# A change to a kernel

A Trainium2 kernel in raw Bass. Each change is traced through the code before it is run; then its result is given, and at the end why.

## The inputs

From the reference program:

~~~python
D_MODEL = 1024
BATCH = 1
SEQ = 256
DEPTH = 2
A_HEADS = 4
A_DK = 128
A_DV = 128
A_KD = A_HEADS * A_DK
A_WIDTH = A_HEADS * A_DV
A_CHUNK = 64
B_Q_HEADS = 8
B_KV_HEADS = 2
B_HEAD_DIM = 64
B_WIDTH = B_Q_HEADS * B_HEAD_DIM
B_KV_WIDTH = B_KV_HEADS * B_HEAD_DIM
WINDOW = 128
ROPE_DIM = B_HEAD_DIM // 4
ROPE_THETA = 500000.0
AB_IN_WIDTH = 2 * A_KD + 2 * A_WIDTH + B_WIDTH + 2 * B_KV_WIDTH
AB_OUT_WIDTH = A_WIDTH + B_WIDTH
POOL_WINDOWS = (2, 4, 8, 16)
POOL_GROUPS = 4
POOL_GROUP = D_MODEL // POOL_GROUPS
D_FF = 2816
CONV_WIDTH = 3
N_EVEN = (DEPTH + 1) // 2
N_ODD = DEPTH // 2
ALPHA = (2.0 * DEPTH) ** 0.25
BETA = (8.0 * DEPTH) ** -0.25
LN_EPS = 1e-5
RMS_EPS = 1e-6
F32 = jnp.float32
GRID_W = 64
CTX_LEN = 256
H_M = 4
DH_M = 128
M_W = H_M * DH_M
H_A = 8
H_KV = 2
DH_A = 64
A_Q = H_A * DH_A
A_KV = H_KV * DH_A
GQA_GROUP = H_A // H_KV
WIN_BLOCK = 128
ROPE_THETA_2 = 10000.0
AB_WIDTHS = (M_W, M_W, M_W, M_W, 4 * H_M, A_Q, A_KV, A_KV)
MIX_W = M_W + A_Q
H_C = 4
def setup_inputs(seed=0):
    out = dict(first_inputs(seed))
    for name, value in second_inputs(seed + 1).items():
        if name != "x":
            out[name + "_2"] = value
    return out
def setup_inputs(seed=0):
    import zlib
    import numpy as np
    out = dict(_drawn_inputs(seed))
    spreads = {}
    factors = {'ada_b': 2.78,
     'hgrn_norm_g': 8.0,
     'attn_sinks': 8.0,
     'pool_scale': 8.0,
     'ffn_conv_b': 8.0,
     'b_mod_2': 6.262,
     'ab_norm_w_2': 8.0,
     'ab_sink_2': 8.0,
     'gla_gate_up_2': 3.499,
     'gla_gate_b_2': 2.741,
     'gla_norm_w_2': 8.0,
     'peer_wq_2': 7.605,
     'peer_keys_2': 7.685,
     'peer_u_2': 8.0,
     'peer_v_2': 7.586}
    for name, (base, spread) in spreads.items():
        noise = np.random.default_rng([zlib.crc32(name.encode()), seed]).standard_normal(out[name].shape)
        drawn = base * np.exp(spread * noise) if base else spread * noise
        out[name] = __import__('jax').numpy.asarray(drawn.astype(out[name].dtype))
    for name, factor in factors.items():
        out[name] = (out[name] * factor).astype(out[name].dtype)
    return out
~~~

## The kernel

This version passes the check below. Parts that the changes do not touch are left out, as marked.

~~~python
from contextlib import ExitStack
import numpy as np
import concourse.bass as bass
from concourse import mybir
from concourse.alu_op_type import AluOpType as ALU
ACT = mybir.ActivationFunctionType
AX = mybir.AxisListType
F32 = mybir.dt.float32
I32 = mybir.dt.int32
U32 = mybir.dt.uint32
BF16 = mybir.dt.bfloat16
F32R = mybir.dt.float32r
P = 128
D = 1024
KD = D // P
T = 256
NT = T // P
H = 4
D_FF = 2816
KF = D_FF // P
LEVELS = 7
A_HEADS, A_DIM, GQA = 8, 64, 4
N_KEYS, PEER_H, TOPK = 128, 8, 16
POOL_WINDOWS = (2, 4, 8, 16)
ALPHA = float((2.0 * 2) ** 0.25)
# ... lines 26 to 32 left out
    def __init__(self, nc, name):
        self.nc, self.name, self.ctx, self.sems = nc, name, ExitStack(), []
# ... lines 35 to 40 left out
    def sb(self, name, shape, dt=F32):
        return self.ctx.enter_context(self.nc.sbuf_tensor(f"{self.name}_{name}", shape, dt))[:]
    def ps(self, name, shape):
        return self.ctx.enter_context(self.nc.psum_tensor(f"{self.name}_{name}", shape, F32))[:]
    def sem(self, name):
        s = self.nc.alloc_semaphore(f"{self.name}_{name}")
        self.sems.append(s)
        return s
class Steps:
    def __init__(self, eng, sem):
        self.eng, self.sem, self.n = eng, sem, 0
    def done(self, ins):
        ins.then_inc(self.sem, 1)
        self.n = self.n + 1
    def wait(self):
        self.eng.wait_ge(self.sem, self.n)
    def link(self, ins):
        self.done(ins)
        self.wait()
# ... lines 60 to 78 left out
            def _(sp):
                for dst, src in pairs:
                    sp.dma_start(dst, src).then_inc(s_loaded, 16)
                sp.wait_ge(s_loaded, 16 * len(pairs))
def products(nc, out, lhs, rhs, start, stop):
    for n, (a, b) in enumerate(((lhs[0], rhs[0]), (lhs[0], rhs[1]), (lhs[1], rhs[0]))):
        ins = nc.tensor.matmul(out, a, b, start=start and n == 0, stop=stop and n == 2, skip_group_check=True)
# ... lines 86 to 90 left out
        s_hi = st.sem("hi")
# ... lines 92 to 94 left out
            def _(sp):
                ahead.start(sp)
            @block.scalar
            def _(act):
                for k in range(chunks):
                    nc.scalar.activation(pair[0][:, k], src[:, k], ACT.Copy).then_inc(s_hi, 1)
            @block.vector
            def _(dve):
                for k in range(chunks):
                    dve.wait_ge(s_hi, k + 1)
                    nc.vector.tensor_tensor(pair[1][:, k], src[:, k], pair[0][:, k].bitcast(F32), ALU.subtract)
class Ahead:
    def __init__(self, nc, st, name, weights, kc=KD, raw=None):
        self.weights = weights
        self.pieces = 1 if kc <= KD else 2
        self.width = kc // self.pieces * P
        self.raw = st.sb(name + "_raw", [P, 4, self.width]) if raw is None else raw
        self.s_loaded = [st.sem(f"{name}_loaded{r}") for r in range(4)]
    def fetch(self, sp, m, bank, s_lo):
        for i in range(self.pieces):
            slot = bank * self.pieces + i
            if s_lo is not None:
                sp.wait_ge(s_lo, m * self.pieces + i - 3)
            src = self.weights[bass.ds(m, 1), :, i * self.width:(i + 1) * self.width].rearrange("a p c -> p (a c)")
            sp.dma_start(self.raw[:, slot, :], src).then_inc(self.s_loaded[slot], 16)
# ... lines 120 to 128 stand in the diff
        ahead = weights if started else Ahead(nc, st, "own", weights, kc)
        raw = ahead.raw
        w = st.sb("hi", [P, 4, width * P], F32R), st.sb("lo", [P, 4, width * P], F32R)
        acc = st.ps("acc", [P, banks, 512])
        s_loaded = ahead.s_loaded
        s_hi, s_lo, s_used, s_taken, s_extra = (st.sem(n) for n in ("hi", "lo", "used", "taken", "extra"))
        with nc.Block() as block:
            @block.sync
            def _(sp):
# ... lines 138 to 141 left out
                for dst, src in loads:
                    sp.dma_start(dst, src).then_inc(s_extra, 16)
                if loads:
# ... lines 145 to 157 stand in the diff
                def body(m, bank, turn):
                    pe.wait_ge(s_taken, m + 1)
                    for i in range(pieces):
                        pe.wait_ge(s_lo, m * pieces + i + 1)
# ... lines 162 to 165 left out
                        ins.then_inc(s_used, 1)
# ... lines 167 to 173 stand in the diff
                        slot = bank * pieces + i
                        act.wait_ge(s_loaded[slot], turn * 16 + 16)
                        act.wait_ge(s_used, m * pieces + i + 1)
                        nc.scalar.activation(w[0][:, slot, :], raw[:, slot, :], ACT.Copy).then_inc(s_hi, 1)
                def body(m, bank, turn):
                    hi(m + lead, (bank + lead) % banks, turn + (bank + lead) // banks)
                    take(m, bank, turn)
# ... lines 181 to 186 stand in the diff
                for n, evacuate in segments:
# ... lines 188 to 191 left out
                    first += n
# ... lines 193 to 206 stand in the diff
        tiles = t // P
# ... lines 208 to 210 left out
        w = st.sb("hi", [P, 4, n], F32R), st.sb("lo", [P, 4, n], F32R)
        acc = st.ps("acc", [P, tiles * len(groups), 512])
        s_loaded = [st.sem(f"loaded{r}") for r in range(4)]
        s_hi, s_lo, s_used = st.sem("hi"), st.sem("lo"), st.sem("used")
        with nc.Block() as block:
            @block.sync
            def _(sp):
                for k in range(KD):
                    if k >= 4:
                        sp.wait_ge(s_lo, k - 3)
                    sp.dma_start(raw[:, k % 4, :], weights[k]).then_inc(s_loaded[k % 4], 16)
            @block.vector
            def _(dve):
                for k in range(KD):
                    dve.wait_ge(s_hi, k + 1)
                    nc.vector.tensor_tensor(w[1][:, k % 4, :], raw[:, k % 4, :], w[0][:, k % 4, :].bitcast(F32),
                                            ALU.subtract).then_inc(s_lo, 1)
# ... lines 228 to 247 left out
def modulate(nc, name, h, pair, x, mods, shift, cols, ahead=None):
    with Stage(nc, name) as st:
        s_h, s_hi = st.sem("h"), st.sem("hi")
        n = len(cols)
        with nc.Block() as block:
            if ahead:
                @block.sync
                def _(sp):
                    ahead.start(sp)
            @block.vector
            def _(dve):
                for k in range(KD):
                    for i, c in enumerate(cols):
                        half = slice(i * T, (i + 1) * T)
                        nc.vector.tensor_scalar(h[:, k, half], x[:, k, half], mods[:, shift + KD + k, c:c + 1],
                                                mods[:, shift + k, c:c + 1], ALU.mult, ALU.add).then_inc(s_h, 1)
                for k in range(KD):
                    dve.wait_ge(s_hi, k + 1)
# ... lines 266 to 268 left out
            def _(act):
# ... lines 270 to 288 stand in the diff
                    ins = nc.tensor.matmul(ps_var[:, 0:t], mean_of_d, sq[:, k, :], start=(k == 0), stop=(k == KD - 1))
                ins.then_inc(s_var, 1)
# ... lines 291 to 319 stand in the diff
    half = KD // 2
    with Stage(nc, name) as st:
        act_c = st.sb("act_c", [P, KD, n])
        wt = st.sb("weights", [P, 4, half, 512])
        part_sum, pick = st.sb("part_sum", [P, 2, n, 512]), st.sb("pick", [P, n, n])
        rows = st.sb("rows", [n, groups, 512])
        acc = st.ps("acc", [P, 4, 512])
        cols = st.ps("cols", [P, 6 * KD, n])
        s_loaded = [st.sem(f"loaded{r}") for r in range(4)]
        s_silu, s_used, s_row, s_cols, s_bias, s_pick, s_term, s_summed, s_joined = (
            st.sem(k) for k in ("silu", "used", "row", "cols", "bias", "pick", "term", "summed", "joined"))
# ... lines 331 to 361 left out
            def _(act):
                nc.scalar.activation(act_c[:], c, ACT.Silu).then_inc(s_silu, 1)
                for g in range(groups):
                    act.wait_ge(s_joined, g + 1)
                    nc.scalar.activation(rows[:, g, :], acc[0:n, g % 2, :], ACT.Copy).then_inc(s_row, 1)
# ... lines 367 to 396 left out
class Conditioning:
# ... lines 398 to 400 left out
        self.nc, self.weights, self.bias, self.mods, self.ident, self.n = nc, weights, bias, mods, ident, c.shape[2]
# ... lines 402 to 404 left out
        self.acc, self.cols = acc, cols
        self.s_loaded = [st.sem(f"{name}_loaded{r}") for r in range(self.RING)]
        self.s_silu, self.s_used, self.s_row, self.s_cols, self.s_added = (
            st.sem(f"{name}_{k}") for k in ("silu", "used", "row", "cols", "added"))
# ... lines 409 to 420 left out
    def multiply(self, pe, u):
# ... lines 422 to 430 left out
        ins.then_inc(self.s_used, 1)
# ... lines 432 to 437 left out
    def finish(self, dve):
        nc = self.nc
        dve.wait_ge(self.s_cols, self.GROUPS)
        nc.vector.tensor_tensor(self.mods[:], self.cols, bcast(self.bias, self.n), ALU.add).then_inc(self.s_added, 1)
# ... lines 442 to 448 stand in the diff
        with Stage(nc, name + "_up") as up:
            hidden = up.sb("hidden", [P, KF, T])
            raw, s_loaded = up_ahead.raw, up_ahead.s_loaded
            w = up.sb("hi", [P, 4, KD * P], F32R), up.sb("lo", [P, 4, KD * P], F32R)
            acc = up.ps("acc", [P, 4, 512])
            ubuf = up.sb("u", [P, 2, T + 2])
            cbuf, sbuf = up.sb("c", [P, 2, T]), up.sb("s", [P, 2, T])
            s_hi, s_lo, s_summed, s_taken, s_zero = (up.sem(n) for n in ("hi", "lo", "summed", "taken", "zero"))
            s_u, s_tap, s_silu, s_hidden, s_hidden_hi = (up.sem(n) for n in ("u", "tap", "silu", "hidden", "hidden_hi"))
            with nc.Block() as block:
                @block.sync
                def _(sp):
                    each_chunk(sp, 4, 2 * KF - 4, 4, lambda m, slot, turn: up_ahead.fetch(sp, m, slot, s_lo))
                    down_ahead.start(sp)
# ... lines 463 to 477 left out
                    def hi(m, slot, turn):
                        act.wait_ge(s_loaded[slot], turn * 16 + 16)
                        act.wait_ge(s_summed, m + 1)
                        nc.scalar.activation(w[0][:, slot, :], raw[:, slot, :], ACT.Copy).then_inc(s_hi, 1)
# ... lines 482 to 497 left out
                    def body(f, slot, turn):
                        finish(f, slot % 2)
                        taps(f + 1, (slot + 1) % 2, turn * 2 + (slot + 1) // 2)
# ... lines 501 to 509 left out
                def _(dve):
                    nc.vector.memset(ubuf[:], 0.0).then_inc(s_zero, 1)
                    dve.sem_inc(s_tap, 6)
                    def lo(m, slot):
                        dve.wait_ge(s_hi, m + 1)
                        nc.vector.tensor_tensor(w[1][:, slot, :], raw[:, slot, :], w[0][:, slot, :].bitcast(F32),
                                                ALU.subtract).then_inc(s_lo, 1)
# ... lines 517 to 541 left out
                    with dve.Fori(1, KF // 2 - 1) as i:
                        for b in range(2):
                            body(i * 2 + b, b, i)
# ... lines 545 to 551 stand in the diff
        qd, kd = st.sb("qd", [P, 2, H, T]), st.sb("kd", [P, 2, H, T])
        near, far, exp_near, exp_far = (st.sb(n, [P, H, T]) for n in ("near", "far", "exp_near", "exp_far"))
        zeros = st.sb("zeros", [P, T])
        acc = st.ps("acc", [P, 2, H * NT, P])
        ctx_acc = st.ps("ctx_acc", [P, 2, H, T]) if ctx else None
        s_init, s_ready, s_scored, s_kept, s_exp, s_grown = (
            st.sem(n) for n in ("init", "ready", "scored", "kept", "exp", "grown"))
# ... lines 559 to 674 left out
def weighted_values(nc, name, v, width, at, off, out, ctx=None):
    with Stage(nc, name) as st:
        chunks = H * width // P
        acc = st.ps("acc", [P, chunks, T])
# ... lines 679 to 698 left out
            def _(act):
                for c in range(chunks):
                    act.wait_ge(s_summed, c // 2 * 2 + 2)
                    nc.scalar.activation(out[:, c, :], acc[:, c, :], ACT.Copy)
# ... lines 703 to 707 left out
        sq, rstd = st.sb("sq", [P, 2, t]), st.sb("rstd", [P, heads, t])
        acc = st.ps("acc", [P, heads, t])
        s_squared, s_mean, s_step, s_root, s_weighted = (st.sem(n) for n in ("squared", "mean", "step", "root", "weighted"))
        with nc.Block() as block:
            @block.scalar
            def _(act):
                for c in range(chunks):
                    if c >= 2:
                        act.wait_ge(s_mean, c - 1)
                    nc.scalar.activation(sq[:, c % 2, :], o[:, c, :], ACT.Square).then_inc(s_squared, 1)
                act.wait_ge(s_step, 2 * heads)
                nc.scalar.activation(rstd[:], rstd[:], ACT.Sqrt).then_inc(s_root, 1)
            @block.tensor
            def _(pe):
                for c in range(chunks):
                    pe.wait_ge(s_squared, c + 1)
                    nc.tensor.matmul(acc[:, c // per_head, :], mean_of_p, sq[:, c % 2, :], start=(c % per_head == 0),
                                     stop=(c % per_head == per_head - 1)).then_inc(s_mean, 1)
# ... lines 726 to 742 left out
        acc = st.ps("acc", [P, chunks + 1, T])
# ... lines 744 to 747 left out
            def _(pe):
                for c in range(chunks):
                    nc.tensor.matmul(acc[:, c, :], perm_t, qk[:, c, :], start=True, stop=True).then_inc(s_perm, 1)
# ... lines 751 to 761 left out
        s_step = st.sem("step")
# ... lines 763 to 778 left out
            def _(act):
                act.wait_ge(s_step, 12)
                nc.scalar.activation(sin, ang[:], ACT.Sin)
                nc.scalar.activation(cos, cosine[:], ACT.Sin)
def attention(nc, name, tiles, sinks, o, ident):
    with Stage(nc, name) as st:
        pair = 2
# ... lines 786 to 792 left out
        (s_scores, s_step, s_arg, s_exp, s_turned, s_pt, s_values, s_div, s_o, s_back, s_out) = (
            st.sem(n) for n in ("scores", "step", "arg", "exp", "turned", "pt", "values", "div", "o", "back", "out"))
# ... lines 795 to 799 left out
        with nc.Block() as block:
# ... lines 801 to 885 left out
            def _(act):
# ... lines 887 to 898 left out
                def copy(n):
# ... lines 900 to 903 left out
                    nc.scalar.activation(pt[:, n % 2, :, 0:len(vs), :], turned[:, :, 0:len(vs), :], ACT.Copy).then_inc(s_pt, 1)
                def store_tile(n):
                    if n % per_tile == per_tile - 1:
                        act.wait_ge(s_back, n + 1)
                        nc.scalar.activation(o[:, :, tiles[items[n][0]][4]], back[:], ACT.Copy).then_inc(s_out, 1)
                for n in steps:
# ... lines 910 to 916 stand in the diff
        w = st.sb("w", [P, KD, 2, P])
        inv_count = st.sb("inv_count", [P, len(POOL_WINDOWS), T])
        gs = st.sb("gs", [P, KD])
        acc = st.ps("acc", [P, KD, T])
        s_counts, s_loaded, s_step, s_summed = st.sem("counts"), st.sem("loaded"), st.sem("step"), st.sem("summed")
        with nc.Block() as block:
            @block.sync
            def _(sp):
                sp.dma_start(inv_count[:], inv_count_dram).then_inc(s_counts, 16)
                sp.dma_start(w[:], w_pool).then_inc(s_loaded, 16)
            @block.vector
            def _(dve):
# ... lines 929 to 935 left out
                for g, window in enumerate(POOL_WINDOWS):
# ... lines 937 to 942 left out
                    step.link(nc.vector.tensor_tensor(h[:, own, :], src[:, own, pad:], h[:, own, :], ALU.subtract))
# ... lines 944 to 951 stand in the diff
                pe.wait_ge(s_step, 4 + 3 * len(POOL_WINDOWS))
# ... lines 953 to 958 left out
        acc = st.ps("acc", [P, 512])
        cols = st.ps("cols", [P, 2, 4, H])
# ... lines 961 to 965 left out
        s_wide, s_summed, s_step, s_act, s_u, s_cols = (st.sem(n) for n in ("wide", "summed", "step", "act", "u", "cols"))
# ... lines 967 to 1015 left out
            def _(act):
                for d in range(2):
                    act.wait_ge(s_step, 4 + 3 * d)
                    nc.scalar.activation(tmp[d][1][:], tmp[d][0][:], ACT.Exp).then_inc(s_act, 1)
                    act.wait_ge(s_act, 2 * d + 1)
                    nc.scalar.activation(tmp[d][1][:], tmp[d][1][:], ACT.Ln, bias=1.0).then_inc(s_act, 1)
# ... lines 1022 to 1029 left out
        floor, part = st.sb("floor", [P, 2, 2 * T]), st.sb("part", [P, 2 * T])
# ... lines 1031 to 1147 left out
        acc = st.ps("acc", [P, H, 2 * T])
# ... lines 1149 to 1176 left out
            def _(act):
                for d in range(2):
                    act.wait_ge(s_abs, 2 * d + 1)
                    nc.scalar.activation(e[:], e[:], ACT.Exp).then_inc(s_log, 1)
                    act.wait_ge(s_log, 2 * d + 1)
                    nc.scalar.activation(e[:], e[:], ACT.Ln, bias=1.0).then_inc(s_log, 1)
# ... lines 1183 to 1198 left out
        total, tiles = 2 * PEER_H, pair[0].shape[2] // P
# ... lines 1200 to 1202 left out
        w = st.sb("hi", [P, 4, KD * P], F32R), st.sb("lo", [P, 4, KD * P], F32R)
        q = st.sb("q", [P, 4, t])
        s, rest = st.sb("s", [P, 4, tiles, N_KEYS]), st.sb("rest", [P, 2, tiles, N_KEYS])
        acc, scores = st.ps("acc", [P, 4, 512]), st.ps("scores", [P, 2, 512])
        s_keys, s_hi, s_lo, s_used, s_taken, s_scores, s_copied, s_step, s_best = (
            st.sem(n) for n in ("keys", "hi", "lo", "used", "taken", "scores", "copied", "step", "best"))
# ... lines 1209 to 1211 left out
            def _(sp):
                sp.dma_start(keys[:], keys_dram).then_inc(s_keys, 16)
                each_chunk(sp, 4, total - 4, 4, lambda m, slot, turn: ahead.fetch(sp, m, slot, s_lo))
# ... lines 1215 to 1231 left out
                def body(m, slot, turn):
                    query(m, slot)
                    score(m - 1, (slot - 1) % 4)
# ... lines 1235 to 1242 left out
                def hi(m, slot, turn):
                    act.wait_ge(s_loaded[slot], turn * 16 + 16)
                    act.wait_ge(s_used, m + 1)
                    nc.scalar.activation(w[0][:, slot, :], raw[:, slot, :], ACT.Copy).then_inc(s_hi, 1)
# ... lines 1247 to 1255 left out
                def body(m, slot, turn):
                    hi(m + 2, (slot + 2) % 4, turn + (slot + 2) // 4)
                    take(m, slot)
                    copy(m - 1, (slot - 1) % 4)
# ... lines 1260 to 1278 left out
            def _(pool):
                for m in range(total):
                    pool.wait_ge(s_hi, m + 1)
                    nc.gpsimd.tensor_tensor(w[1][:, m % 4, :], raw[:, m % 4, :], w[0][:, m % 4, :].bitcast(F32),
                                            ALU.subtract).then_inc(s_lo, 1)
# ... lines 1284 to 1286 left out
        acc = st.ps("acc", [P, 2, KD, P])
        s_turned, s_taken = st.sem("turned"), st.sem("taken")
# ... lines 1289 to 1298 left out
            def _(act):
                for i in range(tiles):
                    act.wait_ge(s_turned, i + 1)
                    nc.scalar.activation(rows[:, i, :], acc[:, i % 2].rearrange("p k c -> p (k c)"), ACT.Copy).then_inc(s_taken, 1)
def fetched_experts(nc, name, rows, top, where, uv_rows, x, gate, iota, ident, upcoming=None):
    with Stage(nc, name) as st:
# ... lines 1305 to 1308 left out
        index, weights = st.sb("experts", [P, tiles, slots], U32), st.sb("share", [P, tiles, slots])
# ... lines 1310 to 1313 left out
        hit, pick, total = st.sb("hit", [P, P, TOPK], BF16), st.sb("pick", [P, 2, P]), st.sb("total", [P, PEER_H])
# ... lines 1315 to 1320 left out
        s_step, s_exp, s_chosen, s_scored, s_gelu, s_weighted, s_diag, s_summed, s_out, s_turned, s_added = (
            st.sem(n) for n in ("step", "exp", "chosen", "scored", "gelu", "weighted", "diag", "summed", "out", "turned", "added"))
        beside = None
# ... lines 1324 to 1329 left out
        with nc.Block() as block:
            if beside:
                @block.sync
                def _(sp):
                    beside.sync(sp)
# ... lines 1335 to 1480 left out
            def _(pe):
# ... lines 1482 to 1495 left out
                for i in range(tiles):
                    if i >= 2:
                        pe.wait_ge(s_out, i - 1)
                    for e in range(slots):
# ... lines 1500 to 1511 left out
                        ins.then_inc(s_summed, 1)
# ... lines 1513 to 1519 stand in the diff
        rows = st.sb("rows", [P, tiles, D])
        top, where = st.sb("top", [P, tiles, 2 * PEER_H, TOPK]), st.sb("index", [P, tiles, 2 * PEER_H, TOPK], U32)
        with Stage(nc, name + "_pick") as sel:
            pair = sel.sb("hi", [P, KD, t], F32R), sel.sb("lo", [P, KD, t], F32R)
# ... lines 1524 to 1530 stand in the diff
VECTORS = [("c", KD), ("ada_b", 2 * 6 * KD), ("ln_g", 4 * KD), ("ln_b", 4 * KD), ("lb_raw", H), ("norm_g", 1),
# ... lines 1532 to 1536 left out
def offsets(fields):
    at, out = 0, {}
    for name, n in fields:
        out[name] = (at, at + n)
        at += n
    return out, at
# ... lines 1543 to 1549 stand in the diff
                               vec("ln_b")[:, (2 * layer + i) * KD:(2 * layer + i + 1) * KD])
        conv = lambda layer: vec("conv").rearrange("p (l f j) -> p l f j", l=2, j=4)[:, layer]
        ada_b = lambda layer: vec("ada_b")[:, layer * 6 * KD:(layer + 1) * 6 * KD]
        modulation(nc, "mod0", c, d["ada_w"][0], ada_b(0), mods, con("ident"))
# ... lines 1554 to 1575 stand in the diff
        s_step, s_sig, s_exp, s_clamped = st.sem("step"), st.sem("sig"), st.sem("exp"), st.sem("clamped")
        with nc.Block() as block:
            @block.scalar
            def _(act):
                nc.scalar.activation(k, f, ACT.Sigmoid, scale=-1.0).then_inc(s_sig, 1)
                act.wait_ge(s_sig, 1)
                nc.scalar.activation(f, f, ACT.Sigmoid).then_inc(s_sig, 1)
                act.wait_ge(s_step, 1)
# ... lines 1584 to 1587 left out
            def _(dve):
# ... lines 1589 to 1596 left out
                for h in range(H):
                    step.done(nc.vector.tensor_scalar(k[:, h, :], k[:, h, :], rest[:, h:h + 1], None, ALU.mult))
# ... lines 1599 to 1605 stand in the diff
        v = mix.sb("v", [P, NT, 2 * P + 3 * P])
        positions, perm = mix.sb("positions", [P, T], I32), mix.sb("perm", [P, P])
        inv_freq, mask = mix.sb("inv_freq", [P, 1]), mix.sb("mask", [P, 2 * P])
        with Stage(nc, "hgrn") as st:
            q, f, gate, k, g = (st.sb(n, [P, H, T]) for n in ("q", "f", "gate", "k", "g"))
            o = st.sb("o", [P, H, T])
            at, off = st.sb("at", [P, H * NT, P]), st.sb("off", [P, H, P])
# ... lines 1613 to 1622 left out
        with Stage(nc, "swa") as st:
# ... lines 1624 to 1627 left out
            attention(nc, "swa_attention",
                      [(lambda c: qk[:, c, 0:P], [qk[:, GQA, 0:P]], values[0:1], mask[:, P:2 * P], slice(0, P)),
                       (lambda c: qk[:, c, P:2 * P], [qk[:, GQA, :]], values, mask[:], slice(P, 2 * P))],
                      vec("sinks"), cat[:, H:, :], con("ident"))
# ... lines 1632 to 1638 stand in the diff
        lat = slice(T, 2 * T)
        c = vec("c_2").rearrange("p (k n) -> p k n", n=2)
        ln = lambda layer, i: (vec("ln_w_2")[:, (2 * layer + i) * KD:(2 * layer + i + 1) * KD],
# ... lines 1642 to 1673 stand in the diff
        s_stored = st.sem("stored")
        with nc.Block() as block:
            @block.sync
# ... lines 1677 to 1683 stand in the diff
        qk = mix.sb("qk", [P, GQA + 1, 2 * T])
        v = mix.sb("v", [P, 2 * NT, 5 * P])
        perm, tables, mask = mix.sb("perm", [P, P]), mix.sb("tables", [P, 2, T]), mix.sb("mask", [P, NT, 2 * T])
        with Stage(nc, "mlstm") as st:
            q, k, gate, o = (st.sb(n, [P, H, 2 * T]) for n in ("q", "k", "gate", "o"))
# ... lines 1689 to 1701 left out
        with Stage(nc, "window") as st:
# ... lines 1703 to 1707 left out
            attention(nc, "window_attention", tiles, vec("sinks_2"), cat[:, H:, :], con("ident"))
# ... lines 1709 to 1716 stand in the diff
        o = mix.sb("o", [P, KD, T])
        with Stage(nc, "gla") as st:
# ... lines 1719 to 1735 left out
                acc = dec.ps("acc", [P, 2, 2 * T])
# ... lines 1737 to 1739 left out
                    def _(pe):
                        for n in range(2):
                            for kc in range(KD):
                                ins = nc.tensor.matmul(acc[0:16, n, :], w_low[:, kc, n * 16:(n + 1) * 16], h[:, kc, :],
                                                       start=(kc == 0), stop=(kc == KD - 1))
                        ins.then_inc(s_low, 1)
                    @block.scalar
                    def _(act):
                        act.wait_ge(s_low, 1)
                        nc.scalar.activation(low[:], acc[0:16], ACT.Copy).then_inc(s_copied, 1)
                gla_decays(nc, "gla_decays", low, gate_up, vec("gla_gate_b_2").rearrange("p (d h) -> p d h", d=2),
                           [[a[:] for a in row] for row in la])
            with Stage(nc, "scores") as sc:
                at, offs = sc.sb("at", [P, H * NT, P]), [sc.sb(f"off{i}", [P, H, P]) for i in range(2)]
# ... lines 1754 to 1759 left out
        head_norm(nc, "gla_norm", o, y, gate, lambda c: vec("gla_norm_w_2")[:, c:c + 1], 2, T, LN_EPS, con("mean_of_p"))
# ... lines 1761 to 1767 stand in the diff
    with Stage(nc, "all") as st:
        vectors, constants = st.sb("vectors", [P, n_vec]), st.sb("constants", [P, n_con])
        x = st.sb("x", [P, KD, 2 * T])
        vec = lambda name: vectors[:, vec_at[name][0]:vec_at[name][1]]
        con = lambda name: constants[:, con_at[name][0]:con_at[name][1]]
# ... lines 1773 to 1778 left out
    kc, mo = w.shape[0] // P, w.shape[1] // P
    return np.ascontiguousarray(w.reshape(kc, P, mo, P).transpose(2, 1, 0, 3).reshape(mo, P, kc * P))
def streamed(w):
    half = w.shape[0] // P // 2
# ... lines 1783 to 1788 left out
    con = np.concatenate([np.ones((P, P)), np.full((P, P), 1 / P), np.full((P, P), 1 / D), np.eye(P),
                          np.broadcast_to(i, (P, P))], 1).astype(f)
# ... lines 1791 to 1794 left out
        half = 2 ** (level - 1)
# ... lines 1796 to 1808 left out
    inv_count = np.stack([1.0 / np.minimum(tt + 1, w) for w in POOL_WINDOWS]).astype(f)
# ... lines 1810 to 1860 left out
    for layer in range(2):
        w[f"peer_uv{layer}"] = np.concatenate([a["peer_u_2"][layer], a["peer_v_2"][layer]], 1)
    spread = lambda v: np.broadcast_to(np.reshape(v, (1, -1)), (P, np.size(v)))
    conv = np.concatenate([a["ffn_conv_w"], a["ffn_conv_b"][:, None, :]], 1)
# ... lines 1865 to 1887 left out
~~~

## The check

Each version is built for the chip and then run in the instruction-level simulator with its race detector on. The run must end, and the outputs must be finite and agree with the reference within bounds. A version can fail by a data race, a semaphore race, a deadlock, NaN or inf, wrong values, a read of memory that it has not written, or a refusal by the build. The simulator fills memory that was never written with NaN and refuses most reads of bytes that still belong to an earlier tile.

## Change 1, to the kernel above

~~~diff
--- before.py
+++ after.py
@@ -120,9 +120,9 @@
     def start(self, sp):
         for m in range(4 // self.pieces):
             self.fetch(sp, m, m, None)
-def project(nc, name, weights, kc, rhs, t, segments, loads=()):
-    with Stage(nc, name) as st:
-        total = sum(n for n, _ in segments)
+def project(nc, name, weights, kc, rhs, t, segments, loads=(), into=None):
+    with Stage(nc, name) as st:
+        total = KD if into else sum(n for n, _ in segments)
         pieces = 1 if kc <= KD else 2
         banks, width = 4 // pieces, kc // pieces
         started = isinstance(weights, Ahead)
@@ -145,13 +145,31 @@
                     sp.wait_ge(s_extra, 16 * len(loads))
             @block.vector
             def _(dve):
-                def body(m, bank, turn):
+                if into:
+                    dve.sem_inc(s_taken, banks)
+                def lo(m, bank, turn):
                     for i in range(pieces):
                         slot = bank * pieces + i
                         dve.wait_ge(s_hi, m * pieces + i + 1)
                         nc.vector.tensor_tensor(w[1][:, slot, :], raw[:, slot, :], w[0][:, slot, :].bitcast(F32),
                                                 ALU.subtract).then_inc(s_lo, 1)
-                each_chunk(dve, 0, total, banks, body)
+                def join(m):
+                    x, gate = into
+                    dve.wait_ge(s_used, m * pieces + 4 + pieces)
+                    for n in range(t // T):
+                        half = slice(n * T, (n + 1) * T)
+                        ins = nc.vector.scalar_tensor_tensor(x[:, m, half], acc[:, m % banks, half], gate[:, m, n:n + 1],
+                                                             x[:, m, half], ALU.mult, ALU.add)
+                    ins.then_inc(s_taken, 1)
+                if into:
+                    lead = banks // 2
+                    for m in range(total + lead):
+                        if m < total:
+                            lo(m, m % banks, m // banks)
+                        if m >= lead:
+                            join(m - lead)
+                else:
+                    each_chunk(dve, 0, total, banks, lo)
             @block.tensor
             def _(pe):
                 pe.sem_inc(s_used, 4)
@@ -167,7 +185,8 @@
                 each_chunk(pe, 0, total, banks, body)
             @block.scalar
             def _(act):
-                act.sem_inc(s_taken, banks)
+                if not into:
+                    act.sem_inc(s_taken, banks)
                 lead = banks // 2
                 def hi(m, bank, turn):
                     for i in range(pieces):
@@ -181,6 +200,10 @@
                 def take(m, bank, turn):
                     act.wait_ge(s_used, m * pieces + 4 + pieces)
                     evacuate(m - first, acc[:, bank, 0:t]).then_inc(s_taken, 1)
+                if into:
+                    for m in range(total):
+                        hi(m, m % banks, m // banks)
+                    return
                 for m in range(lead):
                     hi(m, m, 0)
                 first = 0
@@ -193,14 +216,6 @@
 def copy_to(nc, dst, func=ACT.Copy, scale=1.0):
     def evacuate(index, psum):
         return nc.scalar.activation(dst[:, bass.ds(index, 1), :], psum.unsqueeze(1), func, scale=scale)
-    return evacuate
-def gate_to(nc, dst, gate):
-    def evacuate(index, psum):
-        for n in range(gate.shape[2]):
-            half = slice(n * T, (n + 1) * T)
-            ins = nc.scalar.activation(dst[:, bass.ds(index, 1), half], psum[:, half].unsqueeze(1), ACT.Copy,
-                                       scale=gate[:, bass.ds(index, 1), n])
-        return ins
     return evacuate
 def token_major(nc, name, weights, n, xt, t, dst):
     with Stage(nc, name) as st:
@@ -270,19 +285,32 @@
                 for k in range(KD):
                     act.wait_ge(s_h, (k + 1) * n)
                     nc.scalar.activation(pair[0][:, k], h[:, k], ACT.Copy).then_inc(s_hi, 1)
-def layer_norm(nc, name, x, z, sq, t, gain, bias, mean_of_d, residual=True):
-    with Stage(nc, name) as st:
+class Next:
+    def __init__(self, h, pair, mods, shift, cols, ahead=None, beside=None):
+        self.h, self.pair, self.mods, self.shift, self.cols, self.ahead, self.beside = h, pair, mods, shift, cols, ahead, beside
+def layer_norm(nc, name, x, sq, gain, bias, mean_of_d, then=None):
+    with Stage(nc, name) as st:
+        t = x.shape[2]
         ps_mean, ps_var = st.ps("mean", [P, 512]), st.ps("var", [P, 512])
         rstd = st.sb("rstd", [P, t])
         s_mean, s_var, s_centred, s_squared = st.sem("mean"), st.sem("var"), st.sem("centred"), st.sem("squared")
-        s_step, s_root, s_scaled, s_added = st.sem("step"), st.sem("root"), st.sem("scaled"), st.sem("added")
-        with nc.Block() as block:
+        s_step, s_root, s_scaled = st.sem("step"), st.sem("root"), st.sem("scaled")
+        if then:
+            n = len(then.cols)
+            own_gain, own_bias = st.sb("own_gain", [P, KD]), st.sb("own_bias", [P, KD])
+            next_gain, next_bias = st.sb("next_gain", [P, n, KD]), st.sb("next_bias", [P, n, KD])
+            s_folded, s_h, s_hi, s_other, s_other_hi = (st.sem(k) for k in ("folded", "h", "hi", "other", "other_hi"))
+            at = then.h.shape[2] - t
+            mine = slice(at, at + t)
+        with nc.Block() as block:
+            if then and then.ahead:
+                @block.sync
+                def _(sp):
+                    then.ahead.start(sp)
             @block.tensor
             def _(pe):
                 for k in range(KD):
-                    if residual:
-                        pe.wait_ge(s_added, k + 1)
-                    ins = nc.tensor.matmul(ps_mean[:, 0:t], mean_of_d, z[:, k, :], start=(k == 0), stop=(k == KD - 1))
+                    ins = nc.tensor.matmul(ps_mean[:, 0:t], mean_of_d, x[:, k, :], start=(k == 0), stop=(k == KD - 1))
                 ins.then_inc(s_mean, 1)
                 for k in range(KD):
                     pe.wait_ge(s_squared, k + 1)
@@ -291,29 +319,73 @@
             @block.vector
             def _(dve):
                 step = Steps(dve, s_step)
-                if residual:
-                    for k in range(KD):
-                        nc.vector.tensor_tensor(z[:, k, :], z[:, k, :], x[:, k, :], ALU.add).then_inc(s_added, 1)
+                if then:
+                    folded = Steps(dve, s_folded)
+                    folded.done(nc.vector.tensor_scalar(own_gain[:], gain, ALPHA, None, ALU.mult))
+                    folded.done(nc.vector.tensor_scalar(own_bias[:], bias, ALPHA, None, ALU.mult))
+                    for i, c in enumerate(then.cols):
+                        scale = then.mods[:, then.shift + KD:then.shift + 2 * KD, c]
+                        folded.done(nc.vector.tensor_tensor(next_gain[:, i, :], gain, scale, ALU.mult))
+                        folded.link(nc.vector.tensor_tensor(next_bias[:, i, :], bias, scale, ALU.mult))
+                        folded.link(nc.vector.tensor_tensor(next_bias[:, i, :], next_bias[:, i, :],
+                                                            then.mods[:, then.shift:then.shift + KD, c], ALU.add))
+                    if then.beside:
+                        other, c = then.beside
+                        left = slice(0, at)
+                        for k in range(KD):
+                            nc.vector.tensor_scalar(then.h[:, k, left], other[:, k, :], then.mods[:, then.shift + KD + k, c:c + 1],
+                                                    then.mods[:, then.shift + k, c:c + 1], ALU.mult, ALU.add).then_inc(s_other, 1)
                 dve.wait_ge(s_mean, 1)
                 for k in range(KD):
-                    nc.vector.tensor_tensor(z[:, k, :], z[:, k, :], ps_mean[:, 0:t], ALU.subtract).then_inc(s_centred, 1)
+                    nc.vector.tensor_tensor(x[:, k, :], x[:, k, :], ps_mean[:, 0:t], ALU.subtract).then_inc(s_centred, 1)
+                if then and then.beside:
+                    for k in range(KD):
+                        dve.wait_ge(s_other_hi, k + 1)
+                        nc.vector.tensor_tensor(then.pair[1][:, k, left], then.h[:, k, left], then.pair[0][:, k, left].bitcast(F32),
+                                                ALU.subtract)
+                    nc.vector.tensor_scalar(other, other, ALPHA, None, ALU.mult)
                 dve.wait_ge(s_var, 1)
                 step.link(nc.vector.tensor_scalar(rstd[:], ps_var[:, 0:t], LN_EPS, None, ALU.add))
                 step.link(nc.vector.reciprocal(rstd[:], rstd[:]))
                 dve.wait_ge(s_root, 1)
+                def lo(k):
+                    dve.wait_ge(s_hi, k + 1)
+                    nc.vector.tensor_tensor(then.pair[1][:, k, mine], then.h[:, k, mine], then.pair[0][:, k, mine].bitcast(F32),
+                                            ALU.subtract)
                 for k in range(KD):
-                    nc.vector.tensor_tensor(z[:, k, :], z[:, k, :], rstd[:], ALU.mult).then_inc(s_scaled, 1)
+                    nc.vector.tensor_tensor(x[:, k, :], x[:, k, :], rstd[:], ALU.mult).then_inc(s_scaled, 1)
+                    if then:
+                        dve.wait_ge(s_scaled, k + 1)
+                        for i in range(n):
+                            part = slice(i * T, (i + 1) * T)
+                            nc.vector.tensor_scalar(then.h[:, k, at + i * T:at + (i + 1) * T], x[:, k, part], next_gain[:, i, k:k + 1],
+                                                    next_bias[:, i, k:k + 1], ALU.mult, ALU.add).then_inc(s_h, 1)
+                        if then.pair and k >= 2:
+                            lo(k - 2)
+                if then and then.pair:
+                    lo(KD - 2)
+                    lo(KD - 1)
             @block.scalar
             def _(act):
+                if then and then.beside:
+                    for k in range(KD):
+                        act.wait_ge(s_other, k + 1)
+                        nc.scalar.activation(then.pair[0][:, k, 0:at], then.h[:, k, 0:at], ACT.Copy).then_inc(s_other_hi, 1)
                 for k in range(KD):
                     act.wait_ge(s_centred, k + 1)
-                    nc.scalar.activation(sq[:, k, :], z[:, k, :], ACT.Square).then_inc(s_squared, 1)
+                    nc.scalar.activation(sq[:, k, :], x[:, k, :], ACT.Square).then_inc(s_squared, 1)
                 act.wait_ge(s_step, 2)
                 nc.scalar.activation(rstd[:], rstd[:], ACT.Sqrt).then_inc(s_root, 1)
                 for k in range(KD):
-                    act.wait_ge(s_scaled, k + 1)
-                    nc.scalar.activation(x[:, k, :], z[:, k, :], ACT.Identity, bias=bias[:, k:k + 1],
-                                         scale=gain[:, k:k + 1])
+                    if then and then.pair:
+                        act.wait_ge(s_h, n * (k + 1))
+                        nc.scalar.activation(then.pair[0][:, k, mine], then.h[:, k, mine], ACT.Copy).then_inc(s_hi, 1)
+                    elif then:
+                        act.wait_ge(s_h, n * (k + 1))
+                    else:
+                        act.wait_ge(s_scaled, k + 1)
+                    scale, shift = (own_gain, own_bias) if then else (gain, bias)
+                    nc.scalar.activation(x[:, k, :], x[:, k, :], ACT.Identity, bias=shift[:, k:k + 1], scale=scale[:, k:k + 1])
 def modulation(nc, name, c, weights, bias, mods, ident):
     n = c.shape[2]
     groups = 6 * D // 512
@@ -442,7 +514,7 @@
         dve.wait_ge(self.s_added, 1)
         for scale in (KD, 4 * KD):
             nc.vector.tensor_scalar(self.mods[:, scale:scale + KD, :], self.mods[:, scale:scale + KD, :], 1.0, None, ALU.add)
-def conv_ffn(nc, name, pair, up_ahead, conv, w_down, z, gate):
+def conv_ffn(nc, name, pair, up_ahead, conv, w_down, x, gate):
     with Stage(nc, name) as st:
         hidden_pair = st.sb("hidden_hi", [P, KF, T], F32R), st.sb("hidden_lo", [P, KF, T], F32R)
         down_ahead = Ahead(nc, st, "down", w_down, KF)
@@ -545,7 +617,7 @@
                     for f in (KF - 2, KF - 1):
                         body(f, f % 2, None, more=False)
                     hidden_lo(KF - 1)
-        project(nc, name + "_down", down_ahead, KF, hidden_pair, T, [(KD, gate_to(nc, z, gate))])
+        project(nc, name + "_down", down_ahead, KF, hidden_pair, T, (), into=(x, gate))
 def decayed_scores(nc, name, q, k, directions, masks, at, off, ctx=None):
     with Stage(nc, name) as st:
         nd, last = len(directions), LEVELS + 1 + (ctx is not None)
@@ -910,7 +982,7 @@
                     for work, item in ((exponentials, n), (copy, n - 1), (store_tile, n - 3)):
                         if live(item):
                             work(item)
-def pool_mixer(nc, name, h, w_pool, scale, inv_count_dram, z, gate, scaled):
+def pool_mixer(nc, name, h, w_pool, scale, inv_count_dram, x, gate):
     with Stage(nc, name) as st:
         pad = max(POOL_WINDOWS)
         a, b = st.sb("a", [P, KD, pad + T]), st.sb("b", [P, KD, pad + T])
@@ -944,8 +1016,7 @@
                     src, dst = dst, src
                 dve.wait_ge(s_summed, 1)
                 for m in range(KD):
-                    nc.vector.scalar_tensor_tensor(z[:, m, :], acc[:, m, :], gs[:, m:m + 1], scaled[:, m, :],
-                                                   ALU.mult, ALU.add)
+                    nc.vector.scalar_tensor_tensor(x[:, m, :], acc[:, m, :], gs[:, m:m + 1], x[:, m, :], ALU.mult, ALU.add)
             @block.tensor
             def _(pe):
                 pe.wait_ge(s_loaded, 16)
@@ -1513,7 +1584,7 @@
                         if i and e == 16 - 1:
                             turn(i - 1)
                 turn(tiles - 1)
-def peer(nc, name, x, mods, cols, w_q, keys_dram, uv_rows, iota, ident, upcoming=None):
+def peer(nc, name, x, norm, mods, cols, w_q, keys_dram, uv_rows, iota, ident, upcoming=None):
     with Stage(nc, name) as st:
         t = x.shape[2]
         tiles = t // P
@@ -1524,7 +1595,7 @@
             ahead = Ahead(nc, sel, "wq", w_q)
             with Stage(nc, name + "_in") as tmp:
                 h = tmp.sb("h", [P, KD, t])
-                modulate(nc, name + "_h", h, pair, x, mods, 3 * KD, cols, ahead)
+                layer_norm(nc, name + "_norm", x, h, *norm, Next(h, pair, mods, 3 * KD, cols, ahead))
                 token_rows(nc, name + "_rows", h, rows, ident)
             best_keys(nc, name + "_keys", ahead, pair, keys_dram, top, where)
         fetched_experts(nc, name + "_fetch", rows, top, where, uv_rows, x, mods[:, 5 * KD:, cols[0]:], iota, ident, upcoming)
@@ -1543,7 +1614,7 @@
 def first_block(nc, d, x, vec, con):
     with Stage(nc, "first") as blk:
         mods = blk.sb("mods", [P, 6 * KD, 1])
-        h, z = blk.sb("h", [P, KD, T]), blk.sb("z", [P, KD, T])
+        h = blk.sb("h", [P, KD, T])
         pair = blk.sb("h_hi", [P, KD, T], F32R), blk.sb("h_lo", [P, KD, T], F32R)
         c = vec("c").unsqueeze(2)
         ln = lambda layer, i: (vec("ln_g")[:, (2 * layer + i) * KD:(2 * layer + i + 1) * KD],
@@ -1554,22 +1625,18 @@
         with Stage(nc, "in00") as st:
             ahead = Ahead(nc, st, "in", d["ab_w_in"])
             modulate(nc, "h00", h, pair, x, mods, 0, (0,), ahead)
-            even_mixer(nc, d, ahead, pair, z, mods, vec, con)
-        layer_norm(nc, "ln00", x, z, h, T, *ln(0, 0), con("mean_of_d"))
+            even_mixer(nc, d, ahead, pair, x, mods, vec, con)
         with Stage(nc, "in01") as st:
             ahead = Ahead(nc, st, "up", d["w_up"][0])
-            modulate(nc, "h01", h, pair, x, mods, 3 * KD, (0,), ahead)
-            conv_ffn(nc, "ffn0", pair, ahead, conv(0), d["w_down"][0], z, mods[:, 5 * KD:, :])
-        layer_norm(nc, "ln01", x, z, h, T, *ln(0, 1), con("mean_of_d"))
+            layer_norm(nc, "ln00", x, h, *ln(0, 0), con("mean_of_d"), Next(h, pair, mods, 3 * KD, (0,), ahead))
+            conv_ffn(nc, "ffn0", pair, ahead, conv(0), d["w_down"][0], x, mods[:, 5 * KD:, :])
         modulation(nc, "mod1", c, d["ada_w"][1], ada_b(1), mods, con("ident"))
-        modulate(nc, "h10", h, pair, x, mods, 0, (0,))
-        pool_mixer(nc, "pool", h, d["pool_w"], vec("pool_scale"), d["inv_count"], z, mods[:, 2 * KD:3 * KD, :], x)
-        layer_norm(nc, "ln10", x, z, h, T, *ln(1, 0), con("mean_of_d"), residual=False)
+        layer_norm(nc, "ln01", x, h, *ln(0, 1), con("mean_of_d"), Next(h, None, mods, 0, (0,)))
+        pool_mixer(nc, "pool", h, d["pool_w"], vec("pool_scale"), d["inv_count"], x, mods[:, 2 * KD:3 * KD, :])
         with Stage(nc, "in11") as st:
             ahead = Ahead(nc, st, "up", d["w_up"][1])
-            modulate(nc, "h11", h, pair, x, mods, 3 * KD, (0,), ahead)
-            conv_ffn(nc, "ffn1", pair, ahead, conv(1), d["w_down"][1], z, mods[:, 5 * KD:, :])
-        layer_norm(nc, "ln11", x, z, h, T, *ln(1, 1), con("mean_of_d"))
+            layer_norm(nc, "ln10", x, h, *ln(1, 0), con("mean_of_d"), Next(h, pair, mods, 3 * KD, (0,), ahead))
+            conv_ffn(nc, "ffn1", pair, ahead, conv(1), d["w_down"][1], x, mods[:, 5 * KD:, :])
 def hgrn_gates(nc, name, f, k, g, lb_raw):
     with Stage(nc, name) as st:
         share, lb, rest = st.sb("share", [P, H]), st.sb("lb", [P, H]), st.sb("rest", [P, H])
@@ -1599,7 +1666,7 @@
                     step.done(nc.vector.tensor_scalar(f[:, h, :], f[:, h, :], rest[:, h:h + 1], lb[:, h:h + 1], ALU.mult, ALU.add))
                 step.wait()
                 nc.vector.tensor_scalar(f, f, LN_MIN, None, ALU.max).then_inc(s_clamped, 1)
-def even_mixer(nc, d, ahead, h, z, mods, vec, con):
+def even_mixer(nc, d, ahead, h, x, mods, vec, con):
     with Stage(nc, "mixer") as mix:
         cat = mix.sb("cat", [P, KD, T])
         qk = mix.sb("qk", [P, GQA + 1, T])
@@ -1632,7 +1699,7 @@
         cat_pair = mix.sb("cat_hi", [P, KD, T], F32R), mix.sb("cat_lo", [P, KD, T], F32R)
         ahead = Ahead(nc, mix, "out", d["ab_w_out"], raw=ahead.raw)
         split(nc, "cat_split", cat, cat_pair, ahead)
-        project(nc, "ab_out", ahead, KD, cat_pair, T, [(KD, gate_to(nc, z, mods[:, 2 * KD:3 * KD, :]))])
+        project(nc, "ab_out", ahead, KD, cat_pair, T, (), into=(x, mods[:, 2 * KD:3 * KD, :]))
 def second_block(nc, d, x, out, vec, con):
     with Stage(nc, "second") as blk:
         mods = [blk.sb(f"mods2{layer}", [P, 6 * KD, 2]) for layer in range(2)]
@@ -1642,32 +1709,29 @@
                                vec("ln_b_2")[:, (2 * layer + i) * KD:(2 * layer + i + 1) * KD])
         bias = lambda layer: vec("b_mod_2")[:, layer * 6 * KD:(layer + 1) * 6 * KD]
         streams = x[:, :, 0:T], x[:, :, lat]
+        before = vec("ln_g")[:, 3 * KD:4 * KD], vec("ln_b")[:, 3 * KD:4 * KD]
         def peer_layer(layer, x, cols, upcoming=None):
-            peer(nc, f"peer{layer}", x, mods[layer], cols, d["peer_wq"][layer], d["peer_keys"][layer], d[f"peer_uv{layer}"],
-                 con("iota"), con("ident"), upcoming)
+            peer(nc, f"peer{layer}", x, (*ln(layer, 0), con("mean_of_d")), mods[layer], cols, d["peer_wq"][layer],
+                 d["peer_keys"][layer], d[f"peer_uv{layer}"], con("iota"), con("ident"), upcoming)
         modulation(nc, "mod20", c, d["w_mod"][0], bias(0), mods[0], con("ident"))
-        for layer, mixer in enumerate((mixer_ab, mixer_c)):
+        for layer in range(2):
             with Stage(nc, f"mix{layer}") as st:
                 h = st.sb("h", [P, KD, 2 * T])
                 pair = st.sb("h_hi", [P, KD, 2 * T], F32R), st.sb("h_lo", [P, KD, 2 * T], F32R)
                 ahead = Ahead(nc, st, "in", d[("ab_w_in_2", "gla_w_k_2")[layer]])
-                modulate(nc, f"h2{layer}", h, pair, x, mods[layer], 0, (0, 1), ahead)
-                mixer(nc, d, ahead, h, pair, mods[layer], vec, con)
                 if layer == 0:
-                    with Stage(nc, "norm20") as norm:
-                        layer_norm(nc, "ln20", x, h, norm.sb("sq", [P, KD, 2 * T]), 2 * T, *ln(0, 0), con("mean_of_d"))
+                    layer_norm(nc, "ln11", streams[1], h[:, :, lat], *before, con("mean_of_d"),
+                               Next(h, pair, mods[0], 0, (1,), ahead, (streams[0], 0)))
+                    mixer_ab(nc, d, ahead, h, pair, x, mods[0], vec, con)
                 else:
-                    with Stage(nc, "norm30") as norm:
-                        layer_norm(nc, "ln30", streams[1], h[:, :, lat], norm.sb("sq", [P, KD, T]), T, *ln(1, 0), con("mean_of_d"))
+                    layer_norm(nc, "ln21", x, h, *ln(0, 1), con("mean_of_d"), Next(h, pair, mods[1], 0, (0, 1), ahead))
+                    mixer_c(nc, d, ahead, h, pair, streams[1], mods[1], vec, con)
             if layer == 0:
                 peer_layer(0, x, (0, 1), (c, d["w_mod"][1], bias(1), mods[1]))
             else:
                 peer_layer(1, streams[1], (1,))
-            which = x if layer == 0 else streams[1]
-            t = which.shape[2]
-            with Stage(nc, f"norm{layer}1") as norm:
-                layer_norm(nc, f"ln{layer + 2}1", which, which, norm.sb("sq", [P, KD, t]), t, *ln(layer, 1), con("mean_of_d"),
-                           residual=False)
+        with Stage(nc, "norm31") as norm:
+            layer_norm(nc, "ln31", streams[1], norm.sb("sq", [P, KD, T]), *ln(1, 1), con("mean_of_d"))
         store(nc, "store", out, streams[1])
 def store(nc, name, out, src):
     with Stage(nc, name) as st:
@@ -1677,7 +1741,7 @@
             def _(sp):
                 sp.dma_start(out, src).then_inc(s_stored, 16)
                 sp.wait_ge(s_stored, 16)
-def mixer_ab(nc, d, ahead, h, pair, mods, vec, con):
+def mixer_ab(nc, d, ahead, h, pair, x, mods, vec, con):
     lat = slice(T, 2 * T)
     with Stage(nc, "mixab") as mix:
         cat = mix.sb("cat", [P, KD, 2 * T])
@@ -1709,8 +1773,8 @@
         cat_pair = mix.sb("cat_hi", [P, KD, 2 * T], F32R), mix.sb("cat_lo", [P, KD, 2 * T], F32R)
         ahead = Ahead(nc, mix, "out", d["ab_w_out_2"], raw=ahead.raw)
         split(nc, "cat2_split", cat, cat_pair, ahead)
-        project(nc, "ab2_out", ahead, KD, cat_pair, 2 * T, [(KD, gate_to(nc, h, mods[:, 2 * KD:3 * KD, :]))])
-def mixer_c(nc, d, ahead, h, pair, mods, vec, con):
+        project(nc, "ab2_out", ahead, KD, cat_pair, 2 * T, (), into=(x, mods[:, 2 * KD:3 * KD, :]))
+def mixer_c(nc, d, ahead, h, pair, x, mods, vec, con):
     lat = slice(T, 2 * T)
     with Stage(nc, "mixc") as mix:
         gate = mix.sb("gate", [P, KD, T])
@@ -1761,7 +1825,7 @@
         y_pair = mix.sb("y_hi", [P, KD, T], F32R), mix.sb("y_lo", [P, KD, T], F32R)
         ahead = Ahead(nc, mix, "out", d["gla_w_out_2"], raw=ahead.raw)
         split(nc, "y_split", y, y_pair, ahead)
-        project(nc, "gla_out", ahead, KD, y_pair, T, [(KD, gate_to(nc, h[:, :, lat], mods[:, 2 * KD:3 * KD, 1:2]))])
+        project(nc, "gla_out", ahead, KD, y_pair, T, (), into=(x, mods[:, 2 * KD:3 * KD, 1:2]))
 def program(nc, d, out):
     vec_at, n_vec = offsets(VECTORS)
     con_at, n_con = offsets(CONSTANTS)
~~~

### Trace

1. The hunks in order.
- `project` gains `into`; `total = KD if into`.
- Its vector program becomes `lo` plus a new `join`, which reads `acc` banks and `s_used`, writes `x` and raises `s_taken`. The `banks` seed of `s_taken` moves from ACT to DVE. ACT runs only `hi` and returns.
- `gate_to` is removed.
- `layer_norm` works in place on `x`. It gains `Next`, four small tiles, and the semaphores `folded, h, hi, other, other_hi`; `s_added` and the residual add go.
- `conv_ffn`, `pool_mixer`, `even_mixer`, `mixer_ab` and `mixer_c` write `x` instead of `z` or `h`.
- `peer` calls `layer_norm` where it called `modulate`.
- `first_block` loses `z` and its last norm. `second_block` starts with that norm as `ln11`, and its norms are regrouped.

2. `project` with pieces=1, banks=4, lead=2, total=8. DVE seeds `s_taken`=4 and PE seeds `s_used`=4.
- First trips: lo(0) and lo(1) wait `s_hi` 1 and 2. ACT's hi(0..3) wait `s_used` 1..4, which the seed meets.
- Trip m=2: lo(2), then join(0) waits `s_used` >= 5, raised when PE ends m=0. That needs only lo(0) and `s_taken` >= 1. After join(0), `s_taken`=5.
- Trip m=4: lo(4) waits `s_hi` 5. ACT's hi(4) waits `s_used` 5, already there; then join(2) waits 7. PE m=4 waits `s_taken` >= 5, met by join(0).
- Last trips m=8 and 9: join(6) waits 11 and join(7) waits 12; PE ends at 4+8=12. No cycle.

3. The tighter case is the FFN down projection: pieces=2, banks=2, lead=1. Does DVE starve PE?
- DVE order is lo(0), lo(1), join(0), lo(2), join(1), and so on.
- join(0) waits 0+4+2=6, reached after PE's two pieces of m=0, which need `s_lo` 1 and 2.
- hi(2) waits `s_used` 5 and 6, also from m=0. PE m=2 waits `s_taken` >= 3, that is 2+1 from join(0).
- The last, join(7), waits 14+6=20 and PE ends at 4+16=20.
- SP's fetch waits `s_lo` >= m*2+i-3; for m=2, i=0 this is 1, raised by lo(0).
The loop advances with one bank of slack.

4. Can DVE and PE meet in one PSUM bank? `acc` is `[P, banks, 512]` fp32, so each index is one 2 KiB bank. join(m) reads bank m%banks after the `s_used` count that follows PE's last product for m. PE returns to that bank only after `pe.wait_ge(s_taken, m + 1)`, raised by the last instruction of join(m-banks). With t=512, join issues two instructions on one FIFO queue and the increment sits on the second. ACT no longer touches `acc` here.

5. Are the semaphores of `project` still sound? `s_taken` now has increments from DVE alone, the seed and the joins, and `if not into:` removes ACT's seed, so nothing counts twice. `s_loaded[slot]` is awaited at `turn * 16 + 16` with turn = m // banks; slot 0 with m=4 gives 32, its second load. The `w[0]` overwrite by ACT is behind `s_used`, which is behind `s_lo`, so DVE's reads of `w[0]` and `raw` are also over.

6. Operands of join: `acc` half in PSUM, a `[P,1]` gate in SBUF, `x` in SBUF. The Trainium skill's PSUM page allows one PSUM tensor input to VectorE, and there is only one. The output is fp32 in SBUF. `gate[:, m, n:n+1]` has n=0 for the T-wide calls, and n=0,1 for `mixer_ab` with a two-column gate. `mixer_c` passes `1:2` and `streams[1]`. All indices are in range.

7. `layer_norm`, DVE's folded part. own_gain and own_bias bring `s_folded` to 2, next_gain to 3, the first link to 4, the second to 5; with n=2 the values go on 6, 7, 8. Each in-place update of next_bias follows a wait on its producer, and the last wait covers every tile. ACT reads own_gain only after `s_h`, which DVE raises after these waits. Shapes are `[P, KD]` throughout; `mods[..., c]` is a step of n elements.

8. The in-place x chain. PE reads x for the mean; DVE centres after `s_mean`. ACT squares x[k] after `s_centred` k+1; PE reads sq after `s_squared`; DVE waits `s_var` before x *= rstd. So ACT's reads are finished through PE. Then DVE raises `s_scaled`, waits k+1 itself, reads x[k] into h and raises `s_h`. ACT waits n*(k+1), copies h, and overwrites x[k]. DVE never reads x[k] again. Without `then`, ACT waits `s_scaled` k+1. `s_root` still guards rstd.

9. `sq` is the same buffer as `then.h`. Can DVE write h while PE still reads squares? The h writes start behind `dve.wait_ge(s_var, 1)`, attached to PE's last square product. For `ln11`, sq is `h[:, :, lat]` while the early beside writes go to `h[:, k, 0:256]`, disjoint bytes.

10. Beside path: DVE raises `s_other` 1..8; ACT copies the left half and raises `s_other_hi` 1..8 before its squares. DVE asks for those only after centring, and to raise them ACT waits for nothing from after that, so there is no cycle. `other` is scaled in place after `s_other_hi` 8, hence after all its reads. `lo(k-2)` waits `s_hi` k-1: at k=2 that is 1, needing `s_h` n, already issued; the closing lo(6) and lo(7) need 7 and 8, and ACT gives 8.

11. `Next` with pair None (`ln01`): no lo, no copy, ACT takes the `elif` wait, and h is complete for the pool. At `ln21`, t=512, at=0, n=2; peer layer 1 has t=256, at=0, cols (1,); `ln11` has at=256, col 1. All match the mods columns.

12. Is ALPHA applied exactly once? The old residual added x to z with no ALPHA and the old pool argument was named `scaled`, so the scaling lies in `modulate`'s left-out lines 266 to 268; that is inferred. New: h00 keeps `modulate`. Norms 00, 01, 10, 11, 20, 21 and 30 write x with own_gain = ALPHA*gain and own_bias likewise. `ln11` also scales the context once. The last, `ln31`, uses the plain gain. h is formed from the unscaled normalised value with gain*scale and bias*scale+shift, the same algebra. `before` takes 3*KD:4*KD, the first block's (1,1) norm.

13. Timing of mods: `mod1` overwrites mods after ffn0 has used its gate and before `ln01` needs layer 1. mods[1] is filled during peer0's fetch, before `ln21`. That `first_block` receives the latent half is on left-out lines 1773 to 1778; `store` of `streams[1]` and column 1 agree with it.

14. Space: `z` (8 KiB) and the 16 KiB norm square are gone. Additions are rstd of at most 2 KiB plus small tiles, in stages far from full. PSUM in the norm is two banks. Stage names `ln11`, `ln21`, `ln31` and `peer0_norm` do not repeat.

15. Weighing: no printed line gives a race, a cycle or a changed value. The riskiest new access is DVE's write of h over the squares, closed by `dve.wait_ge(s_var, 1)`; next is join's PSUM read, closed by its `s_used` wait and PE's `s_taken` wait. The remaining doubt is the unseen scaling in `modulate` and in the experts' addition. The forecast is a pass.

Verdict before the run: it passes the check (chance of passing: 89 in 100).

### Result

The version passed the check. It also gave the right result on a Trainium2 chip.

## Why change 1 passed

A near version failed with a data race:

~~~text
RaceCondition: Single-core race (core 0)
WRITE(all_x) without proper synchronization with prior op READ(all_x) which is DVE instruction #927, but this WRITE is only synchronized with DVE instructions through #926.
[cut]
~~~

From that version to this one:

~~~diff
--- before.py
+++ after.py
@@ -336,5 +336,4 @@
                             nc.vector.tensor_scalar(then.h[:, k, left], other[:, k, :], then.mods[:, then.shift + KD + k, c:c + 1],
                                                     then.mods[:, then.shift + k, c:c + 1], ALU.mult, ALU.add).then_inc(s_other, 1)
-                        nc.vector.tensor_scalar(other, other, ALPHA, None, ALU.mult)
                 dve.wait_ge(s_mean, 1)
                 for k in range(KD):
@@ -345,4 +344,5 @@
                         nc.vector.tensor_tensor(then.pair[1][:, k, left], then.h[:, k, left], then.pair[0][:, k, left].bitcast(F32),
                                                 ALU.subtract)
+                    nc.vector.tensor_scalar(other, other, ALPHA, None, ALU.mult)
                 dve.wait_ge(s_var, 1)
                 step.link(nc.vector.tensor_scalar(rstd[:], ps_var[:, 0:t], LN_EPS, None, ALU.add))
~~~

The fragile place is the context half: `ln11` gets `(streams[0], 0)` as `then.beside`. DVE reads `other` eight times to form `then.h[:, k, left]`, then multiplies `other` by ALPHA in place. Each read raises `s_other`. ACT waits `act.wait_ge(s_other, k + 1)` before the copy that raises `s_other_hi`, and DVE waits `dve.wait_ge(s_other_hi, k + 1)` for k = 0 to 7. So the scaling, which stands after that loop, is behind `s_other_hi` = 8, hence behind `s_other` = 8 and all eight reads.

In the near version the scaling followed the read loop at once, with no DVE wait between. Its message has a WRITE of `all_x` unordered with the READ in DVE instruction #927 and ordered only through #926. The message does not name the operands; #927 is likely the k = 0 read, the first after the last `folded.link`. Moving the one line below the `s_other_hi` waits supplies the missing order.

The deciding rule, that issue order on DVE does not by itself order a write after the preceding read, comes from the message. The Trainium skill's VectorE page calls a queued read after write unsafe without a semaphore; it reports no measurement of this write after read. The near version on a chip: not run.

The trace in hindsight. The forecast was right. Step 10 decided it: "`other` is scaled in place after `s_other_hi` 8, hence after all its reads". Step 15 ranked another access as riskiest, itself closed by `s_var`.

Step 7, "a step of n elements", is false at `ln11`: n = `len(then.cols)` = 1, but the `mods2` tiles have 2 columns, so the step is 2. Step 14 counts `rstd` as an addition; its line in `layer_norm` is unchanged, but it is new to the stages where `layer_norm` now stands in place of `modulate`.

Step 12 inferred the ALPHA scaling from left-out lines, step 13 the latent half, and step 14 called stages "far from full" without a total. The pass settles that the values agree and the kernel fits.

To carry over. When an in-place VectorE update is folded in after VectorE reads of the same buffer, find the wait or an explicit drain between the last read and the write, the wait directly or through another engine's semaphore; queue position alone did not satisfy the race detector here.
